# A change to a kernel

A Trainium2 kernel in raw Bass. Each change is traced through the code before it is run; then its result is given, and at the end why.

## The inputs

From the reference program:

~~~python
D_MODEL = 1024
BATCH = 1
SEQ = 256
DEPTH = 1
DEC_BATCH = 1
DEC_SEQ = 32
PAST_LEN = 128
CHUNK = 64
D_MIX = D_MODEL
HGRN_WIDTH = D_MIX // 2
HGRN_KDIM = 128
HGRN_HEADS = HGRN_WIDTH // HGRN_KDIM
HGRN_VDIM = HGRN_WIDTH // HGRN_HEADS
CONV_CH = D_MIX - HGRN_WIDTH
CONV_WIDTH = 31
IN_COLS = 4 * HGRN_WIDTH + 2 * CONV_CH
N_EXPERTS = 32
TOP_K = 4
D_FF = D_MODEL
SWIGLU_LIMIT = 7.0
SWIGLU_ALPHA = 1.702
PLE_DIM = 256
MOE_BLOCK = 128
EPS = 1e-6
kernel_name = 'hybrid_hgrn2_conformer_moe_stream_step'
_drawn_inputs = setup_inputs
def setup_inputs(seed: int = 0) -> dict:
    key = jax.random.key(seed)
    ks = jax.random.split(key, 32)
    f32 = jnp.float32
    def nrm(k, shape, scale):
        return jax.random.normal(k, shape, f32) * scale
    def gain(k, shape):
        return 1.0 + nrm(k, shape, 0.05)
    return {
        'x_prompt': nrm(ks[0], (BATCH, SEQ, D_MODEL), 1.0),
        'x_sample': nrm(ks[1], (DEC_BATCH, DEC_SEQ, D_MODEL), 1.0),
        'state_hgrn': nrm(ks[2], (DEPTH, DEC_BATCH, HGRN_HEADS, HGRN_KDIM, HGRN_VDIM), 0.5),
        'cache_conv': nrm(ks[3], (DEPTH, DEC_BATCH, CONV_WIDTH - 1, CONV_CH), 0.5),
        'p_prompt': nrm(ks[4], (DEPTH, BATCH, SEQ, PLE_DIM), 1.0),
        'p_sample': nrm(ks[5], (DEPTH, DEC_BATCH, DEC_SEQ, PLE_DIM), 1.0),
        'norm_mix': gain(ks[6], (DEPTH, D_MODEL)),
        'w_in': nrm(ks[7], (DEPTH, D_MODEL, IN_COLS), D_MODEL ** -0.5),
        'hgrn_lb_logits': nrm(ks[8], (DEPTH + 1, HGRN_WIDTH), 0.5),
        'hgrn_norm': gain(ks[9], (DEPTH, HGRN_WIDTH)),
        'conv_w': nrm(ks[10], (DEPTH, CONV_WIDTH, CONV_CH), CONV_WIDTH ** -0.5),
        'conv_b': nrm(ks[11], (DEPTH, CONV_CH), 0.01),
        'conv_ln_g': gain(ks[12], (DEPTH, CONV_CH)),
        'conv_ln_b': nrm(ks[13], (DEPTH, CONV_CH), 0.01),
        'w_out': nrm(ks[14], (DEPTH, D_MIX, D_MODEL), D_MIX ** -0.5),
        'norm_ffn': gain(ks[15], (DEPTH, D_MODEL)),
        'w_router': nrm(ks[16], (DEPTH, D_MODEL, N_EXPERTS), D_MODEL ** -0.5),
        'b_router': nrm(ks[17], (DEPTH, N_EXPERTS), 0.01),
        'w_gate_up': nrm(ks[18], (DEPTH, N_EXPERTS, D_MODEL, 2 * D_FF), D_MODEL ** -0.5),
        'b_gate_up': nrm(ks[19], (DEPTH, N_EXPERTS, 2 * D_FF), 0.01),
        'w_down': nrm(ks[20], (DEPTH, N_EXPERTS, D_FF, D_MODEL), D_FF ** -0.5),
        'b_down': nrm(ks[21], (DEPTH, N_EXPERTS, D_MODEL), 0.01),
        'w_ple': nrm(ks[22], (DEPTH, PLE_DIM, D_MODEL), PLE_DIM ** -0.5),
        'norm_ple': gain(ks[23], (DEPTH, D_MODEL)),
        'w_ple_gate': nrm(ks[24], (DEPTH, D_MODEL, D_MODEL), D_MODEL ** -0.5),
        'norm_final': gain(ks[25], (D_MODEL,)),
    }
def setup_inputs(seed=0):
    import zlib
    import numpy as np
    out = dict(_drawn_inputs(seed))
    spreads = {}
    factors = {'b_gate_up': 8.0, 'b_down': 8.0, 'norm_ple': 7.537}
    for name, (base, spread) in spreads.items():
        noise = np.random.default_rng([zlib.crc32(name.encode()), seed]).standard_normal(out[name].shape)
        drawn = base * np.exp(spread * noise) if base else spread * noise
        out[name] = __import__('jax').numpy.asarray(drawn.astype(out[name].dtype))
    for name, factor in factors.items():
        out[name] = (out[name] * factor).astype(out[name].dtype)
    return out
~~~

## The kernel

This version passes the check below. Parts that the changes do not touch are left out, as marked.

~~~python
from contextlib import ExitStack
import numpy as np
import concourse.bass as bass
from concourse import mybir
ALU = mybir.AluOpType
ACT = mybir.ActivationFunctionType
F32 = mybir.dt.float32
BF16 = mybir.dt.bfloat16
I32 = mybir.dt.int32
U32 = mybir.dt.uint32
AX = mybir.AxisListType.X
P = 128
D = 1024
DC = D // P
NB = 3
SEQ, DEC = 256, 32
T = SEQ + DEC
ROWS = [P, P, DEC]
H, KD = 4, 128
W = H * KD
CW = 31
PAD = CW - 1
UP = PAD + SEQ + PAD + DEC
# ... lines 24 to 28 left out
E = 32
# ... lines 30 to 34 left out
MORE = SEQ * TOPK // SLOTS + DEC * TOPK // SLOTS
# ... lines 36 to 45 left out
C_ID, C_TRI, C_ONE, C_IOTA, C_MASK, C_EYE, C_OVER = 0, 128, 256, 384, 448, 640, 674
# ... lines 47 to 71 left out
    def link(self, ins):
        self.engine.wait_ge(self.semaphore, self.inc(ins))
def convolve(V, own, chunks, taps, U, out, par, done, ready):
    for w in taps:
        for cc in chunks:
# ... lines 77 to 85 left out
            else:
                V.scalar_tensor_tensor(out=out[:, cc, 0:SEQ], in0=U[:, cc, w:w + SEQ], scalar=tap,
                                       in1=out[:, cc, 0:SEQ], op0=ALU.mult, op1=ALU.add)
                ins = V.scalar_tensor_tensor(out=out[:, cc, SEQ:T], in0=U[:, cc, w + CV - DEC:w + CV],
                                             scalar=tap, in1=out[:, cc, CV - DEC:CV], op0=ALU.mult, op1=ALU.add)
# ... lines 91 to 94 left out
def program(nc, a, o):
    with ExitStack() as ctx:
        def sb(name, cols, dt=F32):
            return ctx.enter_context(nc.sbuf_tensor(name, [P, cols], dt))
        def sem(name):
            return ctx.enter_context(nc.semaphore(name))
        ps = ctx.enter_context(nc.psum_tensor("ps", [P, 8, 512], F32))
        ring = sb("ring", RING * UNIT)
        cst = sb("cst", C_END)
        par = sb("par", R_XG + DC)
# ... lines 105 to 111 stand in the diff
        pT = sb("pT", 2 * T)
        def cs(at, n, rows=P):
            return cst[0:rows, at:at + n]
        ident, tri, ones = cs(C_ID, P), cs(C_TRI, P), cs(C_ONE, P)
# ... lines 116 to 120 left out
        def blocks(x, b=NB):
            return x.rearrange("p (b n) -> p b n", b=b)
        lbt, oml, lb_m, lb_e = sm(H), sm(H), sm(H), sm(2 * H)
        dec = blocks(sm(H * NCH), H)
        ss, rstd, rs4, brow = sm(NB), sm(NB), sm(1), sm(E)
        hss, hrs = sm(NB * H), sm(NB * H)
        lg, top, topf = blocks(sm(NB * E)), blocks(sm(NB * 8)), blocks(sm(NB * 8))
        topi = blocks(sm(NB * 8).bitcast(U32))
        wts, wsum, ntop = blocks(sm(NB * TOPK)), sm(NB), sm(NB)
        msk4 = sm(4 * E)
        msk, gat, htmp = blocks(msk4[:, 0:NB * E]), blocks(sm(NB * E)), blocks(sm(NB * E))
        posm = blocks(sm(NB * (E + 2)))
        cnt, pmax, over = sm(E), sm(PAIRS), sm(OVER * PAIRS)
        lst, lblk, lcode = sm(LIST), sm(LIST), sm(LIST)
        cur, curg, curw = blocks(sm(NB * 2)), blocks(sm(NB * 2)), blocks(sm(NB * 2))
        ARENA = 15248
        arena = sb("arena", ARENA)
        at = [0]
        def ar(n):
            at[0] += n
            assert at[0] <= ARENA, at[0]
            return arena[:, at[0] - n:at[0]]
# ... lines 143 to 146 left out
        U = blocks(U_flat, H)
        cacc = blocks(ar(H * CV), H)
        Qd, Kd = ar(H * T), ar(H * T)
        KdT_flat = ar(NB * W)
        KdT = blocks(KdT_flat)
        St = [ar(W), ar(W)]
        So = ar(W)
        lev = ar(H * T)
        tails = Kd[0:PAD, 0:2 * W]
        par_rows = cacc[:, 0, 0:2 * P]
        gain_rows = cacc[0:4, 1, 0:2 * P]
        crow = Kd[0:PAD, 0:W]
        A_Q = DC * T
        A_CONV = A_Q + 3 * H * T + H * UP
        A_QD = A_CONV + H * CV
        A_ST = A_QD + 2 * H * T + NB * W
# ... lines 163 to 169 stand in the diff
        ple3, X2 = blocks(ple[:, :]), blocks(acc[:, :])
        lq, lk = xs[:, 0:H * T], xs[:, H * T:2 * H * T]
        og = blocks(arena[:, A_Q:A_Q + NB * W])
        osq = blocks(arena[:, A_Q + NB * W:A_Q + 2 * NB * W])
        pr = blocks(xs[:, 2 * H * T:2 * H * T + NB * 256])
# ... lines 175 to 186 stand in the diff
        def ex(n):
# ... lines 188 to 211 stand in the diff
        def by_token(at, n, t):
            return par[:, at:at + n].unsqueeze(2).broadcast_to([P, n, t])
        S = {n: sem(n) for n in (
            "cst_in", "x_in0", "x_in1", "x_in2", "par_in", "w_in_head", "aux_in", "p_in", "raw_in",
# ... lines 216 to 218 left out
            "proj_mm", "ubsig_ready", "u_ready", "f_sig", "q_ready", "v_ready", "gsig_ready", "g_ready",
            "f_ready", "lnf_ready", "c_ready", "ec_ready", "ed_ready", "edx_ready", "qd_ready", "kd_ready",
            "lev_neg", "lev_exp", "lev_q", "lev_k", "lev_mm", "lev_done", "kdt_mm", "kdt_ready",
            "um_mm", "st_ready", "o_mm", "osq_ready", "gated", "hvar", "hsqrt", "mixa_ready", "mixa_mm", "mixa_copied",
# ... lines 223 to 234 stand in the diff
        S["pl_ready"] = [sem(f"pl_ready{i}") for i in range(6)]
        full = [sem(f"ring_full{i}") for i in range(RING)]
        def slot(u):
            return ring[:, (u % RING) * UNIT:(u % RING + 1) * UNIT]
# ... lines 239 to 249 left out
        def _(sp):
            for b in range(NB):
                src, r = ROW_OF[b]
                sp.dma_start(X2[0:ROWS[b], b, :], src[0, r:r + ROWS[b], :]).then_inc(S[f"x_in{b}"], 16)
# ... lines 254 to 264 left out
            def w_in(u, lo, hi, done):
                sp.dma_start(slot(u).rearrange("p (c n) -> p c n", c=DC)[:, :, lo:hi],
                             a["w_in"][0, :, GROUPS[u] * W + lo:GROUPS[u] * W + hi].rearrange(
                                 "(c p) n -> p c n", p=P)).then_inc(done, 16)
            w_in(0, 0, W // 2, S["w_in_head"])
            for r in range(3):
                sp.dma_start(braw[r * E:(r + 1) * E, :], a["b_gate_up"][0]).then_inc(S["raw_in"], 16)
            w_in(0, W // 2, W, full[0])
            for u in range(1, 6):
                w_in(u, 0, W, full[u])
            for n in range(2):
                u = 6 + n
                sp.wait_ge(S["proj_mm"], PROJ_DONE[u - RING])
                sp.dma_start(slot(u).rearrange("p (c n) -> p c n", c=DC),
                             a["w_out"][0, :, n * W:(n + 1) * W].rearrange("(c p) n -> p c n", p=P)
                             ).then_inc(full[u % RING], 16)
            sp.wait_ge(S["proj_mm"], PROJ_DONE[2])
            sp.dma_start(slot(8)[:, 0:2 * D].rearrange("p (c n) -> p c n", c=2),
# ... lines 283 to 305 left out
            sp.wait_ge(S["table_ready"], 1)
# ... lines 307 to 315 left out
            sp.dma_start(slot(LEAD)[:, 0:(DC - EARLY) * W].rearrange("p (c n) -> p c n", n=W),
                         a["w_ple_gate"][0, EARLY * P:D, W:2 * W].rearrange("(c p) n -> p c n", p=P)
                         ).then_inc(full[LEAD % RING], 16)
            sp.wait_ge(S["gath_mm"], steps * 2 + 2)
            sp.dma_start(nfin, a["norm_final"].rearrange("(o n) -> o n", o=1).broadcast_to([P, D])
                         ).then_inc(S["nfin_in"], 16)
            for b in range(NB):
                sp.wait_ge(S[f"y_ready{b}"], 1)
                dst = outs["yp"][0, b * P:(b + 1) * P, :] if b < 2 else outs["ys"][0]
                sp.dma_start(dst, sg[0:ROWS[b], b, :]).then_inc(S["out_done"], 16)
            sp.wait_ge(S["out_done"], 16 * 7)
        @block.tensor
        def _(pe):
            mm, tr = nc.tensor.matmul, nc.tensor.transpose
# ... lines 330 to 470 left out
            def turn_outputs(b):
                n = ROWS[b]
                pe.wait_ge(S["mixa_ready"], b + 1)
                for c in range(4):
                    t = tr(ps[:, O_BANK[b], c * n:(c + 1) * n], og[0:n, b, c * P:(c + 1) * P], cs(C_ID, n, n))
# ... lines 476 to 479 left out
            for s_, lo in enumerate((PAD + SEQ - PAD, UP - PAD)):
                for cc in range(H):
                    t = tr(ps[0:PAD, 3 + s_, cc * P:(cc + 1) * P], U[:, cc, lo:lo + PAD], ident)
# ... lines 483 to 495 left out
            for cc in range(H):
                t = mm(ps[:, 3, 0:T], ones, cacc[:, cc, 0:T], start=(cc == 0), stop=(cc == H - 1))
# ... lines 498 to 501 left out
            for cc in range(H):
                t = mm(ps[:, 4, 0:T], ones, csq[:, cc, :], start=(cc == 0), stop=(cc == H - 1))
# ... lines 504 to 507 left out
            wple = slot(8)[:, 0:2 * D].rearrange("p (c n) -> p c n", c=2)
            pTc = pT[:, :].rearrange("p (c t) -> p c t", c=2)
            def per_layer(i):
                n, b = divmod(i, NB)
                row_block(pTc, wple[:, :, n * W:(n + 1) * W], b, PL_BANK[i], range(2), 1).then_inc(S["pl_mm"], 1)
# ... lines 513 to 517 left out
            def turn_rows(b):
                n = ROWS[b]
                pe.wait_ge(S["x2_ready"], 2 * b + 2)
                for c in range(DC):
                    t = tr(ps[:, TB[b][c // 4], (c % 4) * n:(c % 4 + 1) * n],
# ... lines 523 to 525 left out
            def router(b):
                n = ROWS[b]
                pe.wait_ge(S["x2_lo"], b + 1)
                pe.wait_ge(S["x2_hi"], b + 1)
                for k in range(DC):
                    t = mm(ps[0:n, 3, b * E:(b + 1) * E], hT[:, k, b * P:b * P + n], wr[:, k * E:(k + 1) * E],
# ... lines 532 to 547 left out
            pe.wait_ge(S["wr_ready"], 1)
# ... lines 549 to 553 left out
            pe.wait_ge(S["msk_ready"], 1)
            mm(ps[:, 0, 0:4 * E], tri, msk4, start=True, stop=False, skip_group_check=True)
            for b2 in range(NB):
                t = mm(ps[:, 0, (b2 + 1) * E:4 * E].rearrange("p (b e) -> p b e", e=E), ones,
                       msk[:, b2, :].unsqueeze(1).broadcast_to([P, NB - b2, E]),
                       start=False, stop=(b2 == NB - 1), skip_group_check=True)
            t.then_inc(S["pos_mm"], 1)
            per_layer(5)
# ... lines 562 to 585 stand in the diff
            for b in range(NB):
                t = tr(ps[0:E, 6, b * P:b * P + ROWS[b]], gat[0:ROWS[b], b, :], cs(C_ID, ROWS[b], ROWS[b]))
            t.then_inc(S["gT_mm"], 1)
            pe.wait_ge(S["bd_in"], 16)
            pe.wait_ge(S["bias_ready"], 1)
            def combine(j, b):
# ... lines 592 to 594 left out
                for n in range(2):
                    if b:
                        pe.wait_ge(S["comb_add"], j * 5 + (n + 1))
                    mm(ps[:, QQ + n, :], gw[:, b * P:(b + 1) * P],
                       ybuf[:, n * 512:(n + 1) * 512], start=True, stop=True).then_inc(S["comb_mm"], 1)
            def combine_sample(j):
                pe.wait_ge(S["comb_add"], j * 5 + 4)
                for n in range(2):
                    for q in range(4):
                        t = mm(ps[q * DEC:(q + 1) * DEC, QQ + 1, n * P:(n + 1) * P], gw[:, SEQ:T],
                               ybuf[:, n * 512 + q * P:n * 512 + (q + 1) * P], start=True, stop=True,
                               tile_position=(0, q * DEC), skip_group_check=True)
                t.then_inc(S["comb_mm"], 1)
            def step(j):
                pe.wait_ge(S["oneh_ready"], j + 1)
                pe.wait_ge(S["xt_ev"], j * 2 + 2)
                for e in range(2):
                    for g in range(2):
                        for h in range(2):
                            lo = g * D + h * 512
                            mm(ps[h * 64:h * 64 + 64, G + 2 * e + g, :], oneh[0:96, e * 64:e * 64 + 64],
                               biasb[0:96, lo:lo + 512], start=True, stop=False,
                               tile_position=(0, h * 64), skip_group_check=True)
# ... lines 618 to 620 left out
                def gate_up(k):
# ... lines 622 to 624 left out
                    for c in range(2):
                        for g in range(2):
                            for h in range(2):
                                lo = g * D + h * 512
                                t = mm(ps[h * 64:h * 64 + 64, G + 2 * e + g, :],
                                       xT[:, 2 * kk + c, e * 64:e * 64 + 64], w[:, c, lo:lo + 512],
                                       start=False, stop=(kk == 3 and c == 1),
                                       tile_position=(0, h * 64), skip_group_check=True)
                    t.then_inc(S["unit_done"], 1)
                def turn_hidden(e):
                    pe.wait_ge(S["hid_ready"], j * 2 + e + 1)
                    for r in range(4):
                        t = tr(ps[:, QQ + e, r * P:(r + 1) * P],
                               ubuf[:, 512 * e + r:512 * e + r + 509:4], ident)
                    t.then_inc(S["hidt_mm"], 1)
                def down(k):
# ... lines 641 to 643 left out
                    for c in range(4):
                        for n in range(2):
                            t = mm(ps[n * 64:n * 64 + 64, PP + e, :],
                                   hidT[:, 4 * e + c, half * 64:half * 64 + 64], w[:, c, n * 512:(n + 1) * 512],
                                   start=(half == 0 and c == 0), stop=(half == 1 and c == 3),
                                   tile_position=(0, n * 64), skip_group_check=True)
                    t.then_inc(S["unit_done"], 1)
                gate_up(0)
                gate_up(1)
                pe.wait_ge(S["y_ev"], j * 2 + 2)
                gather(j + 1)
# ... lines 655 to 661 stand in the diff
                combine_sample(j)
                gate_up(6)
                turn_hidden(0)
                gate_up(7)
                pe.wait_ge(S["selg_ready"], j + 1)
                pe.wait_ge(S["comb_add"], j * 5 + 5)
                for b in range(NB):
                    t = tr(ps[:, QQ + 1, b * P:b * P + ROWS[b]], selg[0:ROWS[b], b, :],
                           cs(C_ID, ROWS[b], ROWS[b]))
                t.then_inc(S["gw_mm"], 1)
                pe.wait_ge(S["xt_ev"], j * 2 + 4)
# ... lines 673 to 682 left out
            pe.wait_ge(S["table_ready"], 1)
# ... lines 684 to 690 left out
            for i in range(6):
                b, n = i // 2, i % 2
                if b < 2:
                    t = mm(ps[:, i, :], gw[:, b * P:(b + 1) * P], ybuf[:, n * W:(n + 1) * W], start=True, stop=True)
                else:
                    for q in range(4):
                        t = mm(ps[q * DEC:(q + 1) * DEC, i, 0:P], gw[:, SEQ:T],
                               ybuf[:, n * W + q * P:n * W + (q + 1) * P], start=True, stop=True,
                               tile_position=(0, q * DEC))
                t.then_inc(S["comb_mm"], 1)
            for b in range(NB):
                n = ROWS[b]
                if b < 2:
                    pe.wait_ge(S["comb_add"], steps * 5 + (2, 6)[b])
                for c in range(DC):
                    t = tr(ps[:, T3_BANK[2 * b + c // 4], (c % 4) * n:(c % 4 + 1) * n],
# ... lines 707 to 710 left out
            late = slot(LEAD)[:, 0:(DC - EARLY) * W].rearrange("p (c n) -> p c n", n=W)
# ... lines 712 to 720 left out
        def _(act):
            fn, copy = nc.scalar.activation, nc.scalar.copy
            act.dma_start(crow, a["cache_conv"][0, 0]).then_inc(S["aux_in"], 16)
            act.dma_start(Ss.rearrange("p (h v) -> p h v", h=H),
                          a["state_hgrn"][0, 0].rearrange("h k v -> k h v")).then_inc(S["aux_in"], 16)
            act.dma_start(brow, a["b_router"].broadcast_to([P, E])).then_inc(S["aux_in"], 16)
            for b in range(NB):
                src = a["p_prompt"][0, 0, b * P:(b + 1) * P, :] if b < 2 else a["p_sample"][0, 0]
                act.dma_start(pr[0:ROWS[b], b, :], src).then_inc(S["p_in"], 16)
# ... lines 730 to 736 left out
            def gate_chunks(dst, lo, hi, col):
                act.dma_start(dst[:, lo:hi, :], a["w_ple_gate"][0, lo * P:hi * P, col:col + W].rearrange(
                    "(c p) n -> p c n", p=P)).then_inc(S["gate_in"], 16)
            for b in range(NB):
                act.wait_ge(S[f"x_in{b}"], 16)
                if b == 2:
                    act.wait_ge(S["zero_ready"], 1)
# ... lines 744 to 750 left out
            def rows_out(write, bank, b, n=0):
                if b < 2:
                    return write(slice(0, P), slice(n * W, (n + 1) * W), ps[:, bank, :])
                for q in range(4):
                    ins = write(slice(0, DEC), slice(n * W + q * P, n * W + (q + 1) * P),
                                ps[q * DEC:(q + 1) * DEC, bank, 0:P])
# ... lines 757 to 761 left out
            copy(pT[:, 0:T], ps[:, 1, 0:T])
            copy(pT[:, T:2 * T], ps[:, 2, 0:T])
            copy(U[:, :, PAD + SEQ:PAD + SEQ + PAD],
# ... lines 765 to 778 left out
            for cc in range(H):
                act.wait_ge(S["proj_mm"], 4 + cc + 1)
                copy(h4(qf)[:, cc, :], ps[:, ROUND[(4 + cc) % 6], 0:T]).then_inc(S["q_ready"], 1)
# ... lines 782 to 784 left out
            for b in range(NB):
# ... lines 786 to 788 left out
                copy(KdT[0:ROWS[b], b, :], ps[0:ROWS[b], 1 + b % 2, :]).then_inc(S["kdt_ready"], 1)
            for b in range(NB):
                act.wait_ge(S["proj_mm"], 16 + b + 1)
                rows_out(lambda rows, cols, x: copy(v[rows, b, cols], x), ROUND[(16 + b) % 6], b
                         ).then_inc(S["v_ready"], 1)
            for b in range(NB):
                act.wait_ge(S["proj_mm"], 19 + b + 1)
                rows_out(lambda rows, cols, x: fn(g[rows, b, cols], x, ACT.Sigmoid), ROUND[(19 + b) % 6], b
                         ).then_inc(S["gsig_ready"], 1)
            for b in range(NB):
                act.wait_ge(S["o_mm"], min(4 * b + 4, NCH))
                n = ROWS[b]
                copy(og[0:n, b, :], ps[0:n, O_BANK[b], :])
                for h in range(H):
                    hs = slice(h * KD, (h + 1) * KD)
# ... lines 804 to 809 left out
            for s_ in range(2):
                copy(tails[:, s_ * W:(s_ + 1) * W], ps[0:PAD, 3 + s_, :]).then_inc(S["tail_ready"], 1)
# ... lines 812 to 819 left out
            act.dma_start(outs["cp"][0, 0], tails[:, 0:W]).then_inc(S["out_done"], 16)
            act.dma_start(outs["cs"][0, 0], tails[:, W:2 * W]).then_inc(S["out_done"], 16)
            act.wait_ge(S["mixa_mm"], NB)
            gate_chunks(gate0, FREE, DC, 0)
            gate_chunks(gate1, 0, 3, W)
# ... lines 825 to 827 left out
            def per_layer(i):
                n, b = divmod(i, NB)
                act.wait_ge(S["pl_mm"], i + 1)
                rows_out(lambda rows, cols, x: copy(ple3[rows, b, cols], x), PL_BANK[i], b, n
# ... lines 832 to 835 left out
                act.wait_ge(S["cn_ready"], cc + 1)
                fn(csq[:, cc, :], cacc[:, cc, 0:T], ACT.Sigmoid).then_inc(S["csig_ready"], 1)
            act.wait_ge(S["mixc_ready"], H)
# ... lines 839 to 862 stand in the diff
                copy(hT[:, 4:8, b * P:b * P + n], ps[:, ((3, 4), (1, 2), (5, 6))[b][1], 0:4 * n].rearrange(
                    "p (c t) -> p c t", c=4)).then_inc(S["x2_hi"], 1)
            def square_of(b):
                act.wait_ge(S["x2_ready"], 2 * b + 2)
# ... lines 867 to 908 stand in the diff
                    fn(sgm[:, cols], gbuf[:, cols], ACT.Sigmoid, scale=ALPHA).then_inc(S["sig_ready"], 1)
                    act.wait_ge(S["hidt_mm"], j * 2 + (n + 1))
                    copy(hidT[:, 4 * n:4 * n + 4, :],
                         ps[:, 6 + n, :].rearrange("p (c s) -> p c s", c=4)).then_inc(S["hidt_ev"], 1)
                for e in range(2):
                    act.wait_ge(S["unit_done"], j * PER + 10 + 2 * e)
                    rows = slice(e * 64, e * 64 + 64)
                    copy(ybuf[rows, 0:512], ps[0:64, 4 + e, :])
                    copy(ybuf[rows, 512:D], ps[64:P, 4 + e, :]).then_inc(S["y_ev"], 1)
            with act.Fori(0, PAIRS) as j:
                step(j)
            act.wait_ge(S["table_ready"], 1)
# ... lines 921 to 930 left out
            def gate_rows(b):
                for n in range(2):
                    act.wait_ge(S["pg_mm"], 2 * b + n + 1)
                    bank = PG_BANK[2 * b + n]
                    if b < 2:
                        ins = fn(sg[:, b, n * W:(n + 1) * W], ps[:, bank, :], ACT.Sigmoid, scale=rstd[:, b:b + 1])
                    else:
                        for q in range(4):
                            rows = slice(q * DEC, (q + 1) * DEC)
                            ins = fn(sg[0:DEC, b, n * W + q * P:n * W + (q + 1) * P], ps[rows, bank, 0:P],
# ... lines 941 to 959 left out
        def _(pool):
# ... lines 961 to 963 left out
            for n in range(2):
                cols = slice(n * D, (n + 1) * D)
                raw = braw[:, cols]
                link(nc.gpsimd.tensor_copy(biasb[0:96, cols], raw))
                link(nc.gpsimd.tensor_tensor(bres, raw, biasb[0:96, cols], ALU.subtract))
                link(nc.gpsimd.tensor_copy(biasb[E:2 * E, cols], bres[E:2 * E, :]))
                link(nc.gpsimd.tensor_copy(biasb[2 * E:3 * E, cols], bres[2 * E:3 * E, :]))
                link(nc.gpsimd.tensor_tensor(bres[2 * E:3 * E, :], bres[2 * E:3 * E, :], biasb[2 * E:3 * E, cols],
                                             ALU.subtract))
                last = nc.gpsimd.tensor_copy(biasb[2 * E:3 * E, cols], bres[2 * E:3 * E, :])
                if n == 0:
                    link(last)
                else:
                    last.then_inc(S["bias_ready"], 1)
            for l in range(1, NLEV):
                pool.wait_ge(S["lev_exp"], l)
                if l == 1:
                    pool.wait_ge(S["bias_ready"], 1)
                else:
# ... lines 983 to 995 stand in the diff
            own = Own(dve, S["dve"])
            link = own.link
            def zero_rest(x):
                V.memset(x[DEC:64], 0.0)
                return V.memset(x[64:P], 0.0)
            zero_rest(X2[:, 2, :]).then_inc(S["zero_ready"], 1)
            V.memset(hss, 0.0)
            V.memset(msk4[:, NB * E:4 * E], 0.0)
            def mean(n, b):
                dve.wait_ge(S["sq"], NB * n + b + 1)
                V.tensor_scalar(rstd[:, b:b + 1], ss[:, b:b + 1], 1.0 / D, EPS, ALU.mult, ALU.add
# ... lines 1007 to 1023 left out
            V.tensor_tensor(blocks(lb_e, 2), blocks(pcol(R_LB, 2 * H), 2),
                            lb_m.unsqueeze(1).broadcast_to([P, 2, H]), ALU.subtract).then_inc(S["lb_sub"], 1)
            def columns_with_gain(dst, b, done, ready, banks, gain):
                for n in range(2):
                    t = ROWS[b]
# ... lines 1029 to 1053 left out
            V.tensor_tensor(lev.rearrange("p (i t) -> p i t", t=CH),
                            by_chunk[:, :, CH - 1:CH].broadcast_to([P, H * NCH, CH]), by_chunk, ALU.subtract
                            ).then_inc(S["ed_ready"], 1)
            def exponents(l):
# ... lines 1058 to 1064 left out
                middle = c[:, :, m - 1:m].broadcast_to([P, H * T // (2 * m), m])
                V.tensor_tensor(e[:, :, 0:m], middle, c[:, :, 0:m], ALU.subtract)
                V.tensor_tensor(e[:, :, m:2 * m], c[:, :, m:2 * m], middle, ALU.subtract
                                ).then_inc(S["lev_neg"], 1)
            def level_q(l):
# ... lines 1070 to 1072 left out
                else:
                    dve.wait_ge(S["bias_ready"], 1)
                V.tensor_tensor(lq, qf, lev, ALU.mult).then_inc(S["lev_q"], 1)
            def masked(l):
# ... lines 1077 to 1081 left out
                for lo, n, rows in ((0, 2, P), (2, 1, DEC)):
                    dst = (score if l == 0 else stmp)[0:rows, lo:lo + n]
                    ins = V.tensor_tensor(dst, raw[0:rows, lo:lo + n],
# ... lines 1085 to 1120 left out
            def state(i):
# ... lines 1122 to 1125 left out
                if i == 0:
                    dve.wait_ge(S["bias_ready"], 1)
# ... lines 1128 to 1147 left out
            def gated(b):
                n = ROWS[b]
# ... lines 1150 to 1154 left out
            def over_root(b):
                n = ROWS[b]
# ... lines 1157 to 1163 left out
            def outputs_gain(b):
                n = ROWS[b]
# ... lines 1166 to 1191 left out
            V.tensor_tensor(wrc, wrc, by_token(R_FFN, DC, E), ALU.mult).then_inc(S["wr_ready"], 1)
            dve.wait_ge(S["out_done"], 64)
            V.memset(gw[E:2 * E, :], 0.0)
            V.memset(gw[2 * E:P, :], 0.0).then_inc(S["gw_zero"], 1)
# ... lines 1196 to 1200 left out
            link(V.scalar_tensor_tensor(out=cv, in0=ps[:, 3, 0:T].unsqueeze(1).broadcast_to([P, H, T]),
                                        scalar=-1.0 / W, in1=cv, op0=ALU.mult, op1=ALU.add))
# ... lines 1203 to 1206 left out
            V.tensor_scalar(croot, ps[:, 4, 0:T], 1.0 / W, EPS, ALU.mult, ALU.add).then_inc(S["cvar"], 1)
# ... lines 1208 to 1215 left out
            for q in range(4):
                ins = V.tensor_copy(ple3[0:DEC, 2, q * P:(q + 1) * P], ps[q * DEC:(q + 1) * DEC, 3, 0:P])
            ins.then_inc(S["pl_ready"][2], 1)
            dve.wait_ge(S["pl_mm"], 4)
            V.tensor_copy(ple3[:, 0, W:2 * W], ps[:, 4, :]).then_inc(S["pl_ready"][3], 1)
# ... lines 1221 to 1224 left out
            def residual(b):
                for n in range(2):
                    bank = X_BANK[b][n]
                    dve.wait_ge(S["out_mm"], 2 * b + n + 1)
                    if b < 2:
                        x = X2[:, b, n * W:(n + 1) * W]
                        ins = V.tensor_tensor(x, ps[:, bank, :], x, ALU.add)
                    else:
                        for q in range(4):
                            x = X2[0:DEC, b, n * W + q * P:n * W + (q + 1) * P]
                            ins = V.tensor_tensor(x, ps[q * DEC:(q + 1) * DEC, bank, 0:P], x, ALU.add)
                    ins.then_inc(S["x2_ready"], 1)
            def normalise(b):
                invert(1, b)
                V.tensor_scalar(xn2[:, b, :], X2[:, b, :], rstd[:, b:b + 1], None, ALU.mult
                                ).then_inc(S["xn2_ready"], 1)
            def tokens_lo(b):
                n = ROWS[b]
                dve.wait_ge(S["xt2_mm"], 2 * b + 1)
# ... lines 1244 to 1260 stand in the diff
            tokens_lo(1)
# ... lines 1262 to 1268 stand in the diff
                n = ROWS[b]
                ins = V.scalar_tensor_tensor(out=lg[0:n, b, :], in0=ps[0:n, 3, b * E:(b + 1) * E],
                                             scalar=rstd[0:n, b:b + 1], in1=brow[0:n, :],
                                             op0=ALU.mult, op1=ALU.add)
# ... lines 1273 to 1280 left out
            link(V.tensor_copy(topf, topi))
            chosen = selg.rearrange("p b (k e) -> p b k e", k=TOPK)
            link(V.tensor_tensor(chosen, cs(C_IOTA, E).unsqueeze(1).unsqueeze(1).broadcast_to([P, NB, TOPK, E]),
# ... lines 1284 to 1296 stand in the diff
                return x.rearrange("p b e -> p (b e)").unsqueeze(2).broadcast_to([P, NB * 2, SLOTS])
            def columns_of(pair2, x):
                return x[:, :, bass.ds(pair2, 2)]
            def place(out, pair2, offset):
                if offset is None:
                    return V.tensor_copy(out, columns_of(pair2, posm))
                return V.tensor_scalar(out, columns_of(pair2, posm), offset, None, ALU.subtract)
            FIRST = 0
            def select(j, pair2, offset):
                if pair2 is not FIRST:
# ... lines 1307 to 1313 stand in the diff
                              eye[0:96, bass.ds(pair2, 2)].unsqueeze(2).broadcast_to([96, 2, SLOTS])
                              ).then_inc(S["oneh_ready"], 1)
            def weigh(j, pair2, offset):
# ... lines 1317 to 1319 left out
                sel = selg.rearrange("p b (e s) -> p (b e) s", e=2)
                V.tensor_tensor(sel, iota_s, per_slot(curg), ALU.is_equal).then_inc(S["selg_cur"], 1)
                dve.wait_ge(S["selg_cur"], j * 2 + 2)
                V.tensor_tensor(sel, sel, per_slot(curw), ALU.mult).then_inc(S["selg_ready"], 1)
# ... lines 1324 to 1330 stand in the diff
                ins.then_inc(S["xt_ev"], 1)
            select(0, FIRST, None)
            select_bias(0, 0)
            dve.wait_ge(S["wexp"], NB)
# ... lines 1335 to 1338 left out
            zero_rest(gat[:, 2, :]).then_inc(S["gat_ready"], 1)
# ... lines 1340 to 1361 left out
            V.tensor_scalar(tbl[:, 1:1 + LIST], lcode, 2.0, None, ALU.mult).then_inc(S["table_ready"], 1)
            dve.wait_ge(S["pl_mm"], 6)
            link(V.memset(xdec, 0.0))
            dve.wait_ge(S["table_ready"], 1)
            first = dve.value_load(tbl[0:1, 1:2], min_val=0, max_val=E - 2)
            place(posm[:, :, E:E + 2], first, lblk[:, 0:1])
            link(V.tensor_copy(eye[0:96, E:E + 2], eye[0:96, bass.ds(first, 2)]))
            def step(j, this, following):
# ... lines 1370 to 1374 left out
                halves = [slice(e * 512, (e + 1) * 512) for e in range(2)]
                def clamp(e):
                    cols = halves[e]
                    V.tensor_scalar(gbuf[:, cols], ps[:, 2 * e, :], LIMIT, None, ALU.min
                                    ).then_inc(S["gate_ready"], 1)
                    V.tensor_scalar(ubuf[:, cols], ps[:, 2 * e + 1, :], LIMIT, -LIMIT, ALU.min, ALU.max
                                    ).then_inc(S["up_ready"], 1)
                def swish(n):
                    cols = halves[n]
                    dve.wait_ge(S["sig_ready"], j * 2 + (n + 1))
                    V.tensor_tensor(gbuf[:, cols], gbuf[:, cols], sgm[:, cols], ALU.mult).then_inc(S["gs_ready"], 1)
                def hidden(n):
                    cols = halves[n]
                    dve.wait_ge(S["gs_ready"], j * 2 + (n + 1))
                    dve.wait_ge(S["up_ready"], j * 2 + (n + 1))
                    V.scalar_tensor_tensor(out=ubuf[:, cols], in0=ubuf[:, cols], scalar=1.0, in1=gbuf[:, cols],
                                           op0=ALU.add, op1=ALU.mult).then_inc(S["hid_ready"], 1)
# ... lines 1392 to 1402 left out
                V.tensor_copy(gw, ps[:, 7, 0:T]).then_inc(S["gw_ev"], 1)
# ... lines 1404 to 1423 left out
            for i in range(6):
                b, n = i // 2, i % 2
                x = X2[0:ROWS[b], b, n * 512:(n + 1) * 512]
# ... lines 1427 to 1443 left out
            for b in range(NB):
                rows = slice(0, ROWS[b])
                for n in range(2):
                    cols = slice(n * 512, (n + 1) * 512)
# ... lines 1448 to 1489 left out
~~~

## The check

Each version is built for the chip and then run in the instruction-level simulator with its race detector on. The run must end, and the outputs must be finite and agree with the reference within bounds. A version can fail by a data race, a semaphore race, a deadlock, NaN or inf, wrong values, a read of memory that it has not written, or a refusal by the build. The simulator fills memory that was never written with NaN and refuses most reads of bytes that still belong to an earlier tile.

## Change 1, to the kernel above

~~~diff
--- before.py
+++ after.py
@@ -105,7 +105,7 @@
         acc = sb("acc", NB * D)
         ple = sb("ple", NB * D)
         xs = sb("xs", 2 * 3 * D // 2)
-        xs_s = sb("xs_s", D // 2)
+        sam = sb("sam", D // 2)
         bias = sb("bias", D)
         small = sb("small", SMALL)
         tbl = sb("tbl", 32, I32)
@@ -163,7 +163,8 @@
         junk1 = arena[:, A_QD:A_QD + D]
         reset = KdT_flat[:, 0:H * T]
         csq = blocks(U_flat[:, 0:H * T], H)
-        Ss = xs_s[:, 0:W]
+        Ss = sam[:, 0:W]
+        sel = blocks(sam[:, 0:NB * P])
         ubs = KdT_flat[:, 0:H * T]
         xn = blocks(ple[:, :])
         v, g = blocks(ple[:, 0:NB * W]), blocks(ple[:, NB * W:2 * NB * W])
@@ -175,12 +176,11 @@
         score = xs[:, 2 * H * T:2 * H * T + NB * H * CH].rearrange("p (b h t) -> p b h t", b=NB, h=H)
         stmp = xs[:, 2 * H * T + NB * H * CH:3072].rearrange("p (b h t) -> p b h t", b=NB, h=H)
         croot = xs[:, 2016:2016 + T]
-        xn2 = blocks(arena[:, A_CONV + 2 * D:A_CONV + 5 * D])
-        junk2 = arena[:, A_CONV + 5 * D:A_CONV + 6 * D]
+        xn2 = blocks(xs[:, 0:NB * D])
+        junk2 = arena[:, A_CONV:A_CONV + D]
         wr = arena[:, A_QD:A_QD + DC * E]
         braw = xs[0:96, 0:2 * D]
         bres = arena[0:96, A_ST:A_ST + D]
-        mtmp = arena[0:DEC, A_CONV:A_CONV + D // 2].bitcast(BF16)
         def h4(x):
             return blocks(x, H)
         at2 = [A_CONV]
@@ -188,24 +188,22 @@
             at2[0] += n
             assert at2[0] <= ARENA, at2[0]
             return arena[:, at2[0] - n:at2[0]]
-        gath = ex(D)
         xT = blocks(ex(D), DC)
+        selg = blocks(ex(NB * P))
+        oneh = ex(P // 2).bitcast(BF16)
+        ex(64)
+        gw = ex(T)
+        ex(D - 64 - T - NB * P - P // 2)
         gbuf, sgm, ubuf = ex(D), ex(D), ex(D)
         xdec = pT[:, 0:2 * P]
         hidT = blocks(ex(D), DC)
         ybuf = ex(D)
-        gw = ex(T)
-        selg = blocks(ex(NB * P))
-        selb = blocks(ex(NB * P // 2).bitcast(BF16))
-        oneh = ex(P // 2).bitcast(BF16)
         eye = cst[:, C_EYE:C_EYE + E + 2]
         gate0 = blocks(arena[:, 0:DC * W], DC)
         h3T = blocks(arena[:, A_CONV:A_CONV + DC * T], DC)
         sg = blocks(arena[:, A_CONV + DC * T:A_CONV + DC * T + NB * D])
         gate1 = blocks(arena[:, DC * W:DC * W + EARLY * W], EARLY)
         junk3, nfin = xs[:, 0:D], xs[:, D:2 * D]
-        xsb = xs[:, :].bitcast(BF16).rearrange("p (b k n) -> p b k n", b=2, k=3)
-        xssb = xs_s[:, :].bitcast(BF16)
         biasb = bias[:, :].bitcast(BF16)
         def pcol(at, n):
             return par[:, at:at + n]
@@ -223,12 +221,10 @@
             "conv_ready", "mean_mm", "csq_ready", "var_mm", "cvar",
             "csqrt", "cn_ready", "csig_ready", "mixc_ready", "tail_mm", "tail_ready",
             "out_mm", "x2_ready", "pl_mm", "xn2_ready", "xt2_mm", "lg_mm", "top_ready",
-            "wexp", "msk_ready", "gat_ready", "pos_mm", "table_ready", "xs_h", "xs_rh", "xs_rh_s", "xs_m",
-            "xs_rm", "xs_rm_s", "xs_l", "gT_mm", "wr_ready", "x2_lo", "x2_hi", "bias_ready", "zero_ready",
+            "wexp", "msk_ready", "gat_ready", "pos_mm", "table_ready", "gT_mm", "wr_ready", "x2_lo", "x2_hi", "bias_ready", "zero_ready",
             "gw_zero",
             "unit_done", "oneh_ready", "sel_cur", "sel_ready", "selg_cur", "selg_ready",
-            "gath_mm", "gath_ev",
-            "xt3_mm", "xt_ev", "gate_ready", "sig_ready", "up_ready", "gs_ready", "hid_ready", "hidt_mm",
+            "gath_mm", "xt_ev", "gate_ready", "sig_ready", "up_ready", "gs_ready", "hid_ready", "hidt_mm",
             "hidt_ev", "y_ev", "gw_mm", "gw_ev", "comb_mm", "comb_add",
             "rs4_ready", "x3t_mm", "h3_ready", "pg_mm", "pg_sig", "x4_ready", "y_ready0", "y_ready1", "y_ready2",
             "y_scaled", "last_rstd", "out_done")}
@@ -562,24 +558,16 @@
             G, PP, QQ = 0, 4, 6
             def gather(j):
                 pe.wait_ge(S["sel_ready"], j + 1)
-                for n in range(2):
-                    cols = slice(n * 512, (n + 1) * 512)
-                    for b in range(2):
-                        for k in range(3):
-                            mm(ps[:, PP + n, :], selb[:, b, :], xsb[:, b, k, cols],
-                               start=(b == 0 and k == 0), stop=False)
-                    mm(ps[:, PP + n, :], selb[0:96, 2, :], xssb[0:96, cols],
-                       start=False, stop=True).then_inc(S["gath_mm"], 1)
-            def turn_tokens(j):
-                for n in range(2):
-                    pe.wait_ge(S["gath_ev"], j * 2 + (n + 1))
-                    for c in range(4 * n, 4 * n + 4):
-                        lo = 256 * (c // 2) + c % 2
-                        t = tr(ps[:, PP + n, (c % 4) * P:(c % 4 + 1) * P], gath[:, lo:lo + 255:2], ident)
-                    t.then_inc(S["xt3_mm"], 1)
-            pe.wait_ge(S["xs_l"], NB)
+                for c in range(DC):
+                    lo = 256 * (c // 2) + c % 2
+                    for b in range(NB):
+                        t = mm(ps[:, PP + c // 4, (c % 4) * P:(c % 4 + 1) * P],
+                               xn2[0:ROWS[b], b, lo:lo + 255:2], sel[0:ROWS[b], b, :],
+                               start=(b == 0), stop=(b == NB - 1), skip_group_check=True)
+                    if c % 4 == 3:
+                        t.then_inc(S["gath_mm"], 1)
+            pe.wait_ge(S["xn2_ready"], NB)
             gather(0)
-            turn_tokens(0)
             pe.wait_ge(S["gat_ready"], 1)
             pe.wait_ge(S["pl_ready"][4], 1)
             pe.wait_ge(S["pl_ready"][5], 1)
@@ -655,7 +643,6 @@
                 gate_up(2)
                 combine(j, 0)
                 gate_up(3)
-                turn_tokens(j + 1)
                 gate_up(4)
                 combine(j, 1)
                 gate_up(5)
@@ -839,24 +826,6 @@
             gate_chunks(gate1, 3, EARLY, W)
             act.wait_ge(S["out_done"], 64)
             act.dma_start(ybuf[0:E, :], a["b_down"][0]).then_inc(S["bd_in"], 16)
-            def high(b):
-                act.wait_ge(S["xn2_ready"], b + 1)
-                if b < 2:
-                    copy(xsb[:, b, 0, :], xn2[:, b, :]).then_inc(S["xs_h"], 1)
-                else:
-                    copy(xssb[0:DEC, :], xn2[0:DEC, b, :]).then_inc(S["xs_h"], 1)
-            def middle(b):
-                act.wait_ge(*((S["xs_rh"], b + 1) if b < 2 else (S["xs_rh_s"], 1)))
-                if b < 2:
-                    copy(xsb[:, b, 1, :], xn2[:, b, :]).then_inc(S["xs_m"], 1)
-                else:
-                    copy(mtmp, xn2[0:DEC, b, :]).then_inc(S["xs_m"], 1)
-            def low(b):
-                act.wait_ge(*((S["xs_rm"], b + 1) if b < 2 else (S["xs_rm_s"], 1)))
-                if b < 2:
-                    copy(xsb[:, b, 2, :], xn2[:, b, :]).then_inc(S["xs_l"], 1)
-                else:
-                    copy(xssb[2 * DEC:3 * DEC, :], xn2[0:DEC, b, :]).then_inc(S["xs_l"], 1)
             def tokens_hi(b):
                 n = ROWS[b]
                 act.wait_ge(S["xt2_mm"], 2 * b + 2)
@@ -867,42 +836,25 @@
                 square(1, b, junk2)
             square_of(0)
             root(1, 0)
-            high(0)
-            middle(0)
             tokens_hi(0)
             square_of(1)
-            low(0)
             square_of(2)
             root(1, 1)
             tokens_hi(1)
             tokens_hi(2)
             root(1, 2)
-            high(1)
-            high(2)
-            middle(1)
-            middle(2)
-            act.wait_ge(S["xs_m"], NB)
-            copy(xssb[DEC:2 * DEC, :], mtmp)
-            low(1)
-            low(2)
             act.wait_ge(S["top_ready"], 1)
             for b in range(NB):
                 fn(wts[:, b, :], top[:, b, 0:TOPK], ACT.Exp, bias=ntop[:, b:b + 1],
                    accum_out=wsum[:, b:b + 1]).then_inc(S["wexp"], 1)
-            def copy_gathered(j):
-                for n in range(2):
-                    act.wait_ge(S["gath_mm"], j * 2 + (n + 1))
-                    copy(gath[:, n * 512:(n + 1) * 512], ps[:, 4 + n, :]).then_inc(S["gath_ev"], 1)
             per_layer(4)
             per_layer(5)
             act.wait_ge(S["lg_mm"], NB)
             gate_chunks(gate0, 0, FREE, 0)
-            copy_gathered(0)
             act.wait_ge(S["gT_mm"], 1)
             act.wait_ge(S["gw_zero"], 1)
             copy(gw[0:E, :], ps[0:E, 6, 0:T]).then_inc(S["gw_ev"], 1)
             def step(j):
-                copy_gathered(j + 1)
                 for n in range(2):
                     act.wait_ge(S["gate_ready"], j * 2 + (n + 1))
                     cols = slice(n * 512, (n + 1) * 512)
@@ -983,13 +935,6 @@
                     pool.wait_ge(S["lev_mm"], l)
                     pool.wait_ge(S["lev_k"], l - 1)
                 nc.gpsimd.tensor_tensor(lk, kf, lev, ALU.mult).then_inc(S["lev_k"], 1)
-            G = nc.gpsimd
-            rest = xn2[0:DEC, 2, :]
-            pool.wait_ge(S["xs_h"], NB)
-            G.tensor_tensor(rest, rest, xssb[0:DEC, :], ALU.subtract).then_inc(S["xs_rh_s"], 1)
-            pool.wait_ge(S["xs_rh_s"], 1)
-            pool.wait_ge(S["xs_m"], NB)
-            G.tensor_tensor(rest, rest, mtmp, ALU.subtract).then_inc(S["xs_rm_s"], 1)
         @block.vector
         def _(dve):
             V = nc.vector
@@ -1244,17 +1189,11 @@
                 V.tensor_copy(hT[:, 0:4, b * P:b * P + n],
                               ps[:, (3, 1, 5)[b], 0:4 * n].rearrange("p (c t) -> p c t", c=4)
                               ).then_inc(S["x2_lo"], 1)
-            def remainder(b, k):
-                dve.wait_ge(S[("xs_h", "xs_m")[k]], b + 1)
-                V.tensor_tensor(xn2[:, b, :], xn2[:, b, :], xsb[:, b, k, :], ALU.subtract
-                                ).then_inc(S[("xs_rh", "xs_rm")[k]], 1)
             residual(0)
             mean(1, 0)
             normalise(0)
-            remainder(0, 0)
             residual(1)
             tokens_lo(0)
-            remainder(0, 1)
             residual(2)
             mean(1, 1)
             mean(1, 2)
@@ -1262,7 +1201,6 @@
             tokens_lo(2)
             normalise(1)
             normalise(2)
-            remainder(1, 0)
             zero_rest(lg[:, 2, :])
             dve.wait_ge(S["lg_mm"], NB)
             for b in range(NB):
@@ -1284,13 +1222,10 @@
                                  topf[:, :, 0:TOPK].unsqueeze(3).broadcast_to([P, NB, TOPK, E]), ALU.is_equal))
             link(V.tensor_reduce(msk, chosen.rearrange("p b k e -> p b e k"), AX, ALU.add))
             zero_rest(msk[:, 2, :]).then_inc(S["msk_ready"], 1)
-            remainder(1, 1)
             dve.wait_ge(S["pos_mm"], 1)
             link(V.scalar_tensor_tensor(out=htmp, in0=ps[:, 0, 0:NB * E].rearrange("p (b e) -> p b e", b=NB),
                                         scalar=1.0, in1=msk, op0=ALU.add, op1=ALU.mult))
             link(V.tensor_scalar(posm[:, :, 0:E], htmp, -1.0, None, ALU.add))
-            V.tensor_copy(posm[DEC:2 * DEC, 2, 0:E], posm[0:DEC, 2, 0:E])
-            link(V.tensor_copy(posm[2 * DEC:3 * DEC, 2, 0:E], posm[0:DEC, 2, 0:E]))
             link(V.tensor_copy(cnt, ps[:, 0, NB * E:NB * E + E]))
             iota_s = cs(C_IOTA, SLOTS).unsqueeze(1).broadcast_to([P, NB * 2, SLOTS])
             def per_slot(x):
@@ -1307,7 +1242,7 @@
                     dve.wait_ge(S["gath_mm"], j * 2)
                 place(cur, pair2, offset).then_inc(S["sel_cur"], 1)
                 dve.wait_ge(S["sel_cur"], j + 1)
-                V.tensor_tensor(selb.rearrange("p b (e s) -> p (b e) s", e=2), iota_s, per_slot(cur),
+                V.tensor_tensor(sel.rearrange("p b (e s) -> p (b e) s", e=2), iota_s, per_slot(cur),
                                 ALU.is_equal).then_inc(S["sel_ready"], 1)
             def select_bias(j, pair2):
                 V.tensor_copy(oneh[0:96, :].rearrange("p (e s) -> p e s", e=2),
@@ -1324,7 +1259,7 @@
             def tokens_out(j, e):
                 slots = slice(e * 64, e * 64 + 64)
                 for n in range(2):
-                    dve.wait_ge(S["xt3_mm"], j * 2 + (n + 1))
+                    dve.wait_ge(S["gath_mm"], j * 2 + (n + 1))
                     ins = V.tensor_tensor(xT[:, 4 * n:4 * n + 4, slots],
                                           ps[:, 4 + n, :].rearrange("p (c s) -> p c s", c=4)[:, :, slots],
                                           by_token(R_XG + 4 * n, 4, 64), ALU.mult)
~~~

### Trace

1. Inventory in diff order.
 - `xs_s` becomes `sam` (512 columns). `Ss` moves to it, and `sel` takes columns 0:384 in F32.
 - `xn2` moves from the arena to `xs[:, 0:3072]`. `junk2` moves to `A_CONV..A_CONV+1024`. `mtmp` goes.
 - The `ex` layout drops `gath` and `selb`. `xT`, `selg`, `oneh` and `gw` move. `xsb` and `xssb` go.
 - Semaphores `xs_*`, `gath_ev` and `xt3_mm` go.
 - PE: `gather` now multiplies `xn2` by `sel` straight into banks 4 and 5. `turn_tokens` goes, and the wait on `xs_l` becomes `xn2_ready`.
 - ACT: `high`, `middle`, `low` and `copy_gathered` go. Pool: the sample remainders go.
 - DVE: `remainder` and two `posm` row copies go. `select` writes `sel`, and `tokens_out` waits on `gath_mm`.

2. Arithmetic of `gather`. For c=0, `lo` = 0; c=1 gives 1; c=7 gives 769, whose last element is 1023, inside D=1024. Each slice has 128 elements. lhsT is `[r,128]` and rhs is `sel[0:r, b, :]`, `[r,128]`, with r = 128, 128, 32. The output is [128 features, 128 slots]. The old path transposed `gath[:, lo:lo+255:2]` into the same bank and columns, so `xT` gets the same layout. Both operands are F32 in SBUF, and the output is 128 fp32 columns in one bank. The operands are legal and the one-hot sum is as exact as fp32 allows.

3. Does `start` for c=1 spoil c=0 in bank 4? The Trainium skill's PSUM page says the first matmul's flag clears written bits over the whole bank for its quadrants, but not data. The groups run serially: b=0,1,2 of c=0 end before c=1 starts, and c=0 is never added to again. At c=4 the bank changes to 5. The values survive.

4. Counts. `gath_mm` rises at c=3 and c=7, two per gather as before. `tokens_out(j, e)` waits for 2j+1 and 2j+2. For j=0 those are 1 and 2, which `gather(0)` supplies. `select(j)` for j≥1 waits for `gath_mm` 2j, the end of `gather(j-1)`, so `sel` is not overwritten under a reader. SP's `steps * 2 + 2` matches steps+1 gathers. `xn2_ready` reaches 3 from the three `normalise` calls. No wait remains on a removed semaphore in the printed lines.

5. Banks 4 and 5 at `gather(0)`. Which waits went with `xs_l`? It also implied that `tokens_hi(0)` had left bank 4. That is still covered: `router(b)` waits for `x2_hi` b+1 before the gather. `tokens_lo(2)` on bank 5 is covered by `x2_lo`. DVE's bank 4 copy for `pl_mm` 4 precedes `select(0)`, whose `sel_ready` PE awaits. ACT's `per_layer(4)` and `(5)` stood after `low(2)` already, so the removed wait never ordered them. Their bank numbers are not printed.

6. Banks 4 and 5 inside a step. `gather(j+1)` follows `pe.wait_ge(S["y_ev"], j * 2 + 2)`, which covers the ACT readers of the down outputs. The step begins with `xt_ev` 2j+2, so both `tokens_out(j, e)` reads are done. The wait for `xt_ev` 2j+4 is kept after the `selg` transposes; the downs behind it are partly left out.

7. The removed `xt3_mm` also held back writes to `xT`. Its transposes came after `gate_up(3)`, so its arrival showed that expert 0's reads of `xT[..., 0:64]` were over. `gath_mm` now arrives after `gate_up(1)`. Could `tokens_out(j+1, 0)` overwrite slots 0:64 under `gate_up(2)` or `gate_up(3)`? The order on DVE stands in left-out lines. For e=1 the old wait gave no cover either, because `gate_up(4..7)` come later, so a separate order through `unit_done` must exist there. `clamp(0)` needs all of expert 0's units, and a `tokens_out` behind it would be safe. This stays the weakest point, not shown as a fault.

8. `xn2` in `xs`. Its 3072 columns exactly fill `xs`. Earlier tenants are `pr`, `lq`, `lk`, `score`, `stmp`, `croot` and `braw`. `normalise(0)` comes after `residual(0)`, which waits for `out_mm`, behind the mix chain that consumed scores and `croot`. DVE awaits `bias_ready` for `braw`. The old `xsb` filled the same bytes from `xn2_ready` 1 onward. Rows of block 2 past 32 come from zeroed `X2`.

9. Tail users of `xs`. `nfin` is loaded after the last `gath_mm`. `junk3` is written by ACT, which no longer waits for `gath_mm`. ACT's final `unit_done` wait is for units that PE issues after `gather(j+1)`, and the tensor engine page says matmuls finish in program order. The last gather's reads are therefore over.

10. Arena offsets from `A_CONV`. Taking CV as 318 from `UP - PAD`, `cacc` is 0..1272 and `wr` is 1272..1528. The new layout is `xT` 0..1024, `selg` 1024..1408, `oneh` 1408..1472, a gap to 1536, `gw` 1536..1824, and filler to 2048. `gbuf` stays at 2048, so the later buffers keep their places. The end is 7168, below the old end.

11. `selg` and `oneh` overlap `wr`. The first write of `selg` is `chosen`, behind `dve.wait_ge(S["lg_mm"], NB)`, when every router matmul has read `wr`. `oneh` is written later still. `gw` is zeroed earlier, while `wr` is live, but 1536 is past 1528. Its bytes held `Qd`. The memset follows `out_done` 64, which includes the ACT transfers issued after the `og` copies and thus after the last `o_mm`.

12. `junk2` on `cacc`. `square_of(0)` waits for `x2_ready` 2, hence `out_mm` and `mixc_ready`. Is the mixed convolution read from `cacc` by later blocks? Its destination is left out. `tokens_lo(0)` writing `hT` block by block, after that block's output matmul, suits a mix stored in `hT`. `square_of(2)` precedes the `sq` wait in `mean(1, 2)`, so `xT` writes come after it.

13. The end of the arena's use. `h3T` covers 0..2304 and so `gw` now. PE issues the final `gw` matmuls before the transposes that feed `h3T`. In-order matmul completion puts the `gw` reads before their signal.

14. `sel` over `Ss`. The state was read by PE and DVE before the mix outputs existed; `select(0)` is far later. All 128 rows are written. The `sel` inside `weigh` is local and does not hide the outer name in `select`. The dropped `posm` copies fed only rows 32:96 of the split sample operand, and the gather now uses rows 0:32. In rows past 32, the zero mask gives -1.

15. Weighing. Counts, layout, accumulation and operand rules hold, and no read lacks a writer. The riskiest access is the write of `xT` after `gath_mm`, with its DVE neighbours unseen; the e=1 half shows that an order other than `xt3_mm` is in use. The overlap of `selg` with `wr` is closed by `dve.wait_ge(S["lg_mm"], NB)`. The forecast is a pass, with a data race as the leading alternative.

Verdict before the run: it passes the check (chance of passing: 77 in 100).

### Result

The version passed the check. It also gave the right result on a Trainium2 chip.

## Why change 1 passed

A near version failed with a data race:

~~~text
RaceCondition: Single-core race (core 0)
WRITE(arena) without proper synchronization with prior op READ(arena) which is PE instruction #622, but this WRITE is only synchronized with PE instructions through #610.
Prior Instruction I-1070 :  PE Matmult out=[dt.float32@ps_set+1536:[[4096, 128], [1, 288]]] in=[dt.float32@arena_set+8106:[[15248, 128], [1, 288]], dt.float32@cst_set+256:[[738, 128], [1, 128]]] start_tensor_calc=False stop_tensor_calc=True tile_size=(128, 128) tile_position=(0, 0)  update:S[mean_mm]++1
Current Instruction I-2802 : DVE Memset wait:S[out_done]>=64 out=[dt.float32@arena_set+496112:[[15248, 32], [1, 288]]] mode=Const constant=0 
~~~

From that version to this one:

~~~diff
--- before.py
+++ after.py
@@ -190,8 +190,9 @@
             return arena[:, at2[0] - n:at2[0]]
         xT = blocks(ex(D), DC)
-        gw = ex(T)
         selg = blocks(ex(NB * P))
         oneh = ex(P // 2).bitcast(BF16)
-        ex(D - T - NB * P - P // 2)
+        ex(64)
+        gw = ex(T)
+        ex(D - 64 - T - NB * P - P // 2)
         gbuf, sgm, ubuf = ex(D), ex(D), ex(D)
         xdec = pT[:, 0:2 * P]
~~~

The tightest place is the new slot of `gw`, whose rows past 31 are zeroed early, behind only `dve.wait_ge(S["out_done"], 64)`. In the printed order that memset comes before the DVE centres `cv` and fills `croot`, so `cacc` is still in use.

The message gives the base: the PE read at 8106 is `cacc[:, 3, 0:T]`, so `cacc` spans 7152 to 8424. In the near version `gw` follows `xT` at 7152 + 1024 = 8176. The DVE address 496112 is 32 × 15248 + 8176, the same column. The matmul reads 8106 to 8394, so 8176 to 8394 is shared. The `out_done` wait reaches PE only through #610, while the read is #622.

The lines that keep this version right are the order `selg`, `oneh`, `ex(64)`, `gw = ex(T)`. They put `gw` at 8688 to 8976, past `cacc` and past `wr`, which ends at 8680. Without `ex(64)`, `gw` would start at 8624, inside `wr` (not run). `selg` now lies over `cacc` and `wr`, but its printed first write follows `dve.wait_ge(S["lg_mm"], NB)`.

The rule, from the message: a write must be ordered after another engine's earlier read of the same bytes.

The trace in hindsight. The forecast was right. Steps 10 and 11 decided it: `cacc` 0..1272, `wr` to 1528, `gw` from 1536, all recounted. Step 11 weighs `gw` only against `wr` and `Qd`; that `cacc` is the danger at that memset is never said, and step 15 ranks `xT` as riskiest.

Step 8 is right that the whole of the old `xsb` covered the same bytes, but this does not cover the first write: the first copy behind `xn2_ready` 1 filled 1024 BF16 elements, F32 columns 0:512, while `normalise(0)` now writes 0:1024 before that increment.

Step 7 rests on left-out DVE order, step 12 on an unseen destination, step 5 on unprinted bank numbers, and step 9 on the unseen `junk3` write. The pass settles these doubts for the simulator's checks.

To carry over. When a buffer is moved within a shared arena, recompute its interval and compare it with every tenant still read at its first write, an early memset of unused rows included. Then check that this write's wait covers the tenant's last reader.
